# A change to a kernel

A Trainium2 kernel in raw Bass. Each change is traced through the code before it is run; then its result is given, and at the end why.

## The inputs

From the reference program:

~~~python
D_MODEL = 1024
BATCH = 1
SEQ = 2048
DEPTH = 1
DEC_BATCH = 8
DEC_SEQ = 8
PAST_LEN = 4096
PAGE_SIZE = 128
GLA_HEADS = 8
GLA_DK = 32
GLA_DV = 64
GLA_LOW_RANK = 16
GLA_GATE_NORM = 16.0
GLA_CHUNK = 64
SWA_HEADS = 8
SWA_KV_HEADS = 2
SWA_DIM = 64
WINDOW = 128
SWA_BLOCK = 128
MIX_WIDTH = GLA_HEADS * GLA_DV + SWA_HEADS * SWA_DIM
D_FF = -(-8 * D_MODEL // (3 * 256)) * 256
PLE_DIM = 256
EPS = 1e-6
IN_SPLITS = (GLA_HEADS * GLA_DK, GLA_HEADS * GLA_DK, GLA_HEADS * GLA_DV, GLA_HEADS * GLA_DV,
             GLA_LOW_RANK, SWA_HEADS * SWA_DIM, SWA_KV_HEADS * SWA_DIM, SWA_KV_HEADS * SWA_DIM)
D_IN = sum(IN_SPLITS)
kernel_name = "hymba_gla_swa_sink_alibi_decode_step"
_drawn_inputs = setup_inputs
def setup_inputs(seed: int = 0) -> dict:
    key = jax.random.key(seed)
    ks = jax.random.split(key, 24)
    f32 = jnp.float32
    def nrm(k, shape, scale):
        return jax.random.normal(k, shape, f32) * scale
    def gain(k, n):
        return 1.0 + 0.05 * jax.random.normal(k, (DEPTH, n), f32)
    w_buf = min(WINDOW, PAST_LEN)
    return {
        "x_prompt": nrm(ks[0], (BATCH, SEQ, D_MODEL), 1.0),
        "x_sample": nrm(ks[1], (DEC_BATCH, DEC_SEQ, D_MODEL), 1.0),
        "p_prompt": nrm(ks[2], (DEPTH, BATCH, SEQ, PLE_DIM), 1.0),
        "p_sample": nrm(ks[3], (DEPTH, DEC_BATCH, DEC_SEQ, PLE_DIM), 1.0),
        "state_gla": nrm(ks[4], (DEPTH, DEC_BATCH, GLA_HEADS, GLA_DK, GLA_DV), 0.5),
        "cache_swa_k": nrm(ks[5], (DEPTH, DEC_BATCH, w_buf, SWA_KV_HEADS, SWA_DIM), 1.0),
        "cache_swa_v": nrm(ks[6], (DEPTH, DEC_BATCH, w_buf, SWA_KV_HEADS, SWA_DIM), 1.0),
        "w_pre_mix": gain(ks[7], D_MODEL),
        "w_in": nrm(ks[8], (DEPTH, D_MODEL, D_IN), D_MODEL ** -0.5),
        "gla_gate_up": nrm(ks[9], (DEPTH, GLA_LOW_RANK, GLA_HEADS * GLA_DK), GLA_LOW_RANK ** -0.5),
        "gla_gate_b": nrm(ks[10], (DEPTH, GLA_HEADS * GLA_DK), 0.1),
        "gla_norm_w": gain(ks[11], GLA_DV),
        "swa_sinks": nrm(ks[12], (DEPTH, SWA_HEADS), 1.0),
        "w_out": nrm(ks[13], (DEPTH, MIX_WIDTH, D_MODEL), MIX_WIDTH ** -0.5),
        "w_post_mix": gain(ks[14], D_MODEL),
        "w_pre_ffn": gain(ks[15], D_MODEL),
        "w_gate": nrm(ks[16], (DEPTH, D_MODEL, D_FF), D_MODEL ** -0.5),
        "w_up": nrm(ks[17], (DEPTH, D_MODEL, D_FF), D_MODEL ** -0.5),
        "w_down": nrm(ks[18], (DEPTH, D_FF, D_MODEL), D_FF ** -0.5),
        "w_post_ffn": gain(ks[19], D_MODEL),
        "w_ple_gate": nrm(ks[20], (DEPTH, D_MODEL, D_MODEL), D_MODEL ** -0.5),
        "w_ple_proj": nrm(ks[21], (DEPTH, PLE_DIM, D_MODEL), PLE_DIM ** -0.5),
    }
def setup_inputs(seed=0):
    import zlib
    import numpy as np
    out = dict(_drawn_inputs(seed))
    spreads = {}
    factors = {'swa_sinks': 2.744}
    for name, (base, spread) in spreads.items():
        noise = np.random.default_rng([zlib.crc32(name.encode()), seed]).standard_normal(out[name].shape)
        drawn = base * np.exp(spread * noise) if base else spread * noise
        out[name] = __import__('jax').numpy.asarray(drawn.astype(out[name].dtype))
    for name, factor in factors.items():
        out[name] = (out[name] * factor).astype(out[name].dtype)
    return out
~~~

## The kernel

This version passes the check below. Parts that the changes do not touch are left out, as marked.

~~~python
from contextlib import ExitStack
import numpy as np
import concourse.bass as bass
from concourse import mybir
f32 = mybir.dt.float32
f32r = mybir.dt.float32r
u32 = mybir.dt.uint32
ACT = mybir.ActivationFunctionType
ALU = mybir.AluOpType
AX = mybir.AxisListType
P = 128
D_MODEL, SEQ, DEC_BATCH, DEC_SEQ, PLE_DIM, D_FF = 1024, 2048, 8, 8, 256, 2816
HEADS, DK, DV, LOW_RANK, KV_HEADS, SWA_DIM, WINDOW = 8, 32, 64, 16, 2, 64, 128
GATE_NORM, EPS = 16.0, 1e-6
CHUNKS = 4
PT = SEQ // CHUNKS
TILES = PT // P
DB = DEC_BATCH // CHUNKS
DT = DB * DEC_SEQ
T = PT + DT
H = T // 2
KM = D_MODEL // P
KF = D_FF // P // 2
KP = PLE_DIM // P
KVT = P + DT
SCALE_G = DK ** -0.5
SCALE_S = SWA_DIM ** -0.5
FAR = 1e32
NEG = -1e30
ZQ, ZK, ZV, ZSQ, ZSK, ZSV, ZO, ZN = 0, 2, 4, 8, 12, 13, 14, 18
LEVELS = 7
DEC_LEVELS = 3
SLOPES = [2.0 ** (-8.0 * (h + 1) / HEADS) for h in range(HEADS)]
PHASES = [("og", ZN - ZO, KM), ("z", ZO, KM), ("out", KM, KM), ("gu0", 2 * KF, KM), ("dn0", KM, KF),
          ("gu1", 2 * KF, KM), ("dn1", KM, KF),
          ("proj", 2, KM), ("ple", KM, KM)]
OG, ZZ, OUT, GU, PROJ, PLE = 0, 1, 2, 3, 7, 8
UNITS = sum(n for _, n, _ in PHASES)
PAIRS = UNITS // 2
PAIR0 = [sum(n for _, n, _ in PHASES[:i]) // 2 for i in range(len(PHASES) + 1)]
WCOLS = max(k for _, _, k in PHASES) * P
W_PRE, W_POST, W_FFN, W_PFFN, C_GB, C_HN, C_EPS, C_GN, N_COLS = \
    0, KM, 2 * KM, 3 * KM, 4 * KM, 4 * KM + 2, 4 * KM + 3, 4 * KM + 4, 4 * KM + 5
class Signal:
    def __init__(self, sem, chunk, first=0, unit=1):
        self.sem, self.chunk, self.first, self.unit = sem, chunk, first, unit
    def at(self, c, k):
        return c * (self.chunk * self.unit) + (k + self.first) * self.unit
class TileSignal:
    def __init__(self, sem, tile, dec, first=0):
        self.sem, self.tile, self.dec, self.first = sem, tile, dec, first
    def at(self, c, t, k):
        return c * (TILES * self.tile + self.dec) + t * self.tile + (k + self.first)
    def chunk_end(self, c):
        return self.at(c, TILES, self.dec)
def build(nc, A, O):
    ctx = ExitStack()
    with ctx:
        def sb(name, shape, dt=f32):
            return ctx.enter_context(nc.sbuf_tensor(name, shape, dt))
        def sem(name):
            return ctx.enter_context(nc.semaphore(name))
# ... lines 63 to 89 left out
        S = sb("S", [P, 2, 4 * DV])
        Sd = sb("Sd", [P, DB, 2, 4 * DV])
        kwin = sb("kwin", [P, 2, 2, P])
        kdec = sb("kdec", [P, DB, 2, P + DT])
        vsp = sb("vsp", [P, 2, 4 * DV])
        vdec = sb("vdec", [P, DB, 4 * DV])
        vpad = sb("vpad", [P, HEADS * P])
        ke2 = sb("ke2", [P, DB, 2, DT])
        st = sb("st", [P, 9, 16])
        st_dec = sb("st_dec", [P, 8])
        class Region:
            def __init__(self, offset, size):
                self.offset, self.size, self.used = offset, size, 0
            def put(self, name, shape, dt=f32, at=None):
                n = int(np.prod(shape[1:])) * 4
                o = self.used if at is None else at
                assert o + n <= self.size, (name, o + n, self.size)
                self.used = max(self.used, o + n)
                return nc.alloc_sbuf_tensor_at(name, shape, dt, offset=self.offset + o)
        free = nc.sbuf_base
        sz_a, sz_p, sz_f = 2 * KM * T * 4, 3 * KP * T * 4, 2 * KF * T * 4
# ... lines 111 to 118 left out
        qd = [ra.put(f"qd{i}", [P, 2, 4, P // 2]) for i in range(2)]
        A_t = ra.put("A_t", [P, HEADS, P])
        eg = ra.put("eg", [P, 2, P])
        ke = ra.put("ke", [P, 2, P])
# ... lines 123 to 127 left out
        gend = ra.put("gend", [P, 2, DB])
        pt = [ssq[:, 0:4 * P], sqt[:, 0, 0:4 * P], sqt[:, 1, 0:4 * P], pt3[:]]
        pt_dec = sqt[:, 0, 0:2 * P]
        o_sq = tmp_a
        od = rs[:, 0:4 * P]
        nrm = [tmp[:, i, :] for i in range(2)]
        scf = sc[:, :, :, :, :].rearrange("p m h g k -> p (m h g k)")
        rp = Region(free + sz_a, sz_p)
        p_raw = rp.put("p_raw", [P, KP, T])
        ph = rp.put("ph", [P, KP, T], f32r)
        pl = rp.put("pl", [P, KP, T], f32r)
        rp.used = 0
        zt = rp.put("zt", [P, ZO, P])
        qk = rp.put("qk", [P, 2, P])
        um = rp.put("um", [P, DB, 2, 4 * DV])
        rf = Region(free + sz_a + sz_p, sz_f)
        gh = rf.put("gh", [P, KF, T], f32r)
        gl = rf.put("gl", [P, KF, T], f32r)
        rf.used = 0
        z = rf.put("z", [P, ZN, T])
        G = rf.put("G", [P, 2, T])
        lr_t = rf.put("lr_t", [LOW_RANK, T])
        proj = rf.put("proj", [P, KM, T], at=0)
        ps = ctx.enter_context(nc.psum_tensor("ps", [P, 8, 512], f32))
        def acc(s):
            return ps[:, 2 * s:2 * s + 2, 0:H]
        PROJ_ACC = [4, 0, 2, 4, 0, 2, 4, 4]
        PROJ_PREV = {3: 0, 4: 1, 5: 2, 6: 3, 7: 6}
        def half2(ap):
            return ap.rearrange("p (a b) -> p a b", a=2)
        def at(tensor, i):
            return tensor[:, i, :] if isinstance(i, int) else \
                tensor[:, bass.ds(i, 1), :].rearrange("p u n -> p (u n)")
        first_in = sem("first_in")
        consts_in = sem("consts_in")
        consts_set = sem("consts_set")
        w_in = [sem(f"w_in{s}") for s in range(2)]
        w_hi = Signal(sem("w_hi"), UNITS)
        w_lo = Signal(sem("w_lo"), UNITS, 2)
        w_used = Signal(sem("w_used"), UNITS, 2)
        drained = [Signal(sem(f"drained{s}"), PAIRS, 1) for s in range(2)]
        x_in = [Signal(sem(f"x_in{s}"), KM // 2, unit=16) for s in range(2)]
        y_out = [Signal(sem(f"y_out{s}"), KM // 2, unit=16) for s in range(2)]
        p_in = Signal(sem("p_in"), 1, unit=16)
        p_hi = Signal(sem("p_hi"), 1)
        p_lo = Signal(sem("p_lo"), 1)
        sq_x = Signal(sem("sq_x"), KM)
        sq = Signal(sem("sq"), 3 * KM)
        ss = Signal(sem("ss"), 4 * (KM - 2))
        ss_mean = Signal(sem("ss_mean"), 4)
        rs_guess = Signal(sem("rs_guess"), 8)
        rs_newton = Signal(sem("rs_newton"), 12)
        a_hi = Signal(sem("a_hi"), 4 * KM)
        a_lo = Signal(sem("a_lo"), 4 * KM)
        branch = Signal(sem("branch"), 2 * KM)
# ... lines 183 to 196 left out
        L, LD = LEVELS, DEC_LEVELS
# ... lines 198 to 207 left out
        a_vt = TileSignal(sem("a_vt"), 2, 2)
        t_sc = TileSignal(sem("t_sc"), 4, 1)
        v_sc = TileSignal(sem("v_sc"), 9, 1)
        p_diff = TileSignal(sem("p_diff"), 2 * L, 2 * LD)
# ... lines 212 to 245 left out
        loads = [(head_w[:], A["head_w"]), (ident[:], A["ident"]),
# ... lines 247 to 249 left out
                 (sink_dec[:], A["sink_dec"])]
        zeroed = [S, Sd, kwin, kdec, vsp, vdec, vpad, ke2]
        N_SET = len(zeroed) + 5
        block = ctx.enter_context(nc.Block())
        W = {k: A[k].rearrange("u p n -> p u n") for k in ("w_z", "w_out", "w_gu", "w_dn", "w_proj", "w_ple")}
        SRC = {"og": ("w_z", ZO), "z": ("w_z", 0), "out": ("w_out", 0), "gu0": ("w_gu", 0), "gu1": ("w_gu", 2 * KF),
               "dn0": ("w_dn", 0), "dn1": ("w_dn", KM), "proj": ("w_proj", 0), "ple": ("w_ple", 0)}
        def following(i):
            return PHASES[(i + 1) % len(PHASES)]
        def columns(tensor, lo, hi, t, w):
            if isinstance(t, int):
                return tensor[:, lo:hi, t * P:t * P + w]
            return tensor[:, lo:hi, bass.ds(t * P, w)]
        def tokens(t):
            return slice(t * P, t * P + P) if isinstance(t, int) else bass.ds(t * P, P)
        def tile_loop(engine, edge, main):
            def w(t):
                return DT if isinstance(t, int) and t == TILES else P
            edge(0, P, None, None)
            with engine.Fori(0, TILES - 1) as t:
                main(t, P)
                edge(t + 1, P, t, P)
            for t in (TILES - 1, TILES):
                main(t, w(t))
                edge(*((t + 1, w(t + 1)) if t < TILES else (None, None)), t, w(t))
        def is_sample(t):
            return isinstance(t, int) and t == TILES
        def sample_spans(sample):
            return [(b, slice(DEC_SEQ * b, DEC_SEQ * b + DEC_SEQ)) for b in range(DB)] if sample else [(0, slice(0, P))]
        def split_blocks(ap, l):
            return ap.rearrange("p q (b two s) -> p q b two s", two=2, s=1 << l)
        def padded(ap):
            return ap.rearrange("p (j a d) -> p j a d", a=4, d=DV)[:, :, 0:4:3, :]
        @block.sync
        def _(sp):
            def load_unit(c, name, u, pair, s):
                key, off = SRC[name]
                n = A[key].shape[-1]
                sp.wait_ge(w_lo.sem, c * UNITS + pair * 2 + (s + 1))
                sp.dma_start(w_raw[s][:, 0:n], at(W[key], u + off)).then_inc(w_in[s], 16)
# ... lines 290 to 305 left out
        def _(gp):
# ... lines 307 to 313 left out
            def x_square(c, k):
                gp.wait_ge(x_in[k % 2].sem, x_in[k % 2].at(c, k // 2 + 1))
                if k >= 3:
                    gp.wait_ge(ss.sem, ss.at(c, k - 2))
                nc.gpsimd.tensor_tensor(sqt[:, k % 2, :] if k else ssq[:], x[:, k, :], x[:, k, :], ALU.mult
                                        ).then_inc(sq_x.sem, 1)
                if 1 <= k < KM - 1:
                    gp.wait_ge(sq_x.sem, sq_x.at(c, k + 1))
                    if k >= 2:
                        gp.wait_ge(ss.sem, ss.at(c, k - 1))
                    nc.gpsimd.tensor_tensor(ssq[:], ssq[:], sqt[:, k % 2, :], ALU.add).then_inc(ss.sem, 1)
            def add_squares(c, i):
                for k in range(1, KM - 1):
                    gp.wait_ge(sq.sem, sq.at(c, (i - 1) * KM + k + 1))
                    if k >= 2:
                        gp.wait_ge(ss.sem, ss.at(c, i * (KM - 2) + k - 1))
                    nc.gpsimd.tensor_tensor(ssq[:], ssq[:], sqt[:, k % 2, :], ALU.add).then_inc(ss.sem, 1)
            GP = nc.gpsimd
            def diff(c, t, w, l):
                s, e = 1 << l, split_blocks(e_lev[l % 2][:, :, 0:w], l)
                g = split_blocks(gt[:, :, 0:w], l)
                n = w // (2 * s)
                if l >= 2:
                    gp.wait_ge(v_lev.sem, v_lev.at(c, t, 3 * (l - 1)))
                left = g[:, :, :, 0, :]
                mid = g[:, :, :, 0, s - 1:s].broadcast_to([P, 2, n, s])
                GP.tensor_tensor(e[:, :, :, 0, :], mid, left, ALU.subtract).then_inc(p_diff.sem, 1)
                GP.tensor_tensor(e[:, :, :, 1, :], g[:, :, :, 1, :], mid, ALU.subtract).then_inc(p_diff.sem, 1)
            def tile_edge(c, t, w, before, wb):
                if t is not None:
                    if before is not None:
                        gp.wait_ge(a_eg.sem, a_eg.at(c, before, 3))
                        gp.wait_ge(v_lev.sem, v_lev.at(c, before, v_lev.tile))
                        gp.sem_inc(passed["pool"])
                    GP.tensor_copy(gt[:, :, 0:w], columns(G, 0, 2, t, w)).then_inc(p_gt.sem, 1)
                    gp.wait_ge(p_gt.sem, p_gt.at(c, t, 1))
                    diff(c, t, w, 0)
                    diff(c, t, w, 1)
                    for b, r in sample_spans(is_sample(t)):
                        GP.tensor_tensor(gend[:, :, b:b + 1], gt[:, :, r.stop - 1:r.stop],
                                         cols[:, C_GN:C_GN + 1].rearrange("p (a b) -> p a b", a=1)
                                         .broadcast_to([P, 2, 1]), ALU.mult).then_inc(p_gend.sem, 1)
                    gp.wait_ge(v_q.sem, v_q.at(c, t, 2))
                    GP.tensor_tensor(qk[:, :, 0:w], zt[:, ZQ:ZQ + 2, 0:w], zt[:, ZK:ZK + 2, 0:w], ALU.mult
                                     ).then_inc(p_qk.sem, 1)
                if before is not None:
                    sample = is_sample(before)
                    if sample:
                        gp.wait_ge(dec_in.sem, dec_in.at(c, 2 + DB + 4))
                    gp.wait_ge(v_u.sem, v_u.at(c, before, v_u.dec if sample else 1))
                    gp.wait_ge(t_o.sem, t_o.at(c, before, 1))
                    gp.sem_inc(passed["pool"])
                    for n, (b, r) in enumerate(sample_spans(sample)):
                        state = Sd[:, b, :, :] if sample else S[:, :, :]
                        decay = eg[:, :, r.stop - 1:r.stop].broadcast_to([P, 2, 4 * DV])
                        GP.tensor_tensor(state, state, decay, ALU.mult).then_inc(p_s.sem, 1)
                        gp.wait_ge(p_s.sem, p_s.at(c, before, 2 * n + 1))
                        gp.sem_inc(passed["pool"])
                        GP.tensor_tensor(state, state, um[:, b, :, :], ALU.add).then_inc(p_s.sem, 1)
                if t is not None and not is_sample(t):
                    gp.wait_ge(t_sc.sem, t_sc.at(c, t, 4))
                    gp.sem_inc(passed["pool"])
                    GP.tensor_copy(kwin[:, 0, :, :], kwin[:, 1, :, :]).then_inc(p_kshift.sem, 1)
                if t is not None:
                    gp.wait_ge(a_eg.sem, a_eg.at(c, t, a_eg.dec if is_sample(t) else 3))
                    if is_sample(t):
                        for b, r in sample_spans(True):
                            GP.tensor_tensor(ke2[:, b, :, r], zt[:, ZK:ZK + 2, r], ke[:, :, r], ALU.mult
                                             ).then_inc(p_qe.sem, 1)
                    else:
                        GP.tensor_tensor(ke[:, :, :], zt[:, ZK:ZK + 2, :], ke[:, :, :], ALU.mult).then_inc(p_qe.sem, 1)
                    diff(c, t, w, 2)
                if before is not None:
                    if not is_sample(before):
                        gp.wait_ge(t_pv.sem, t_pv.at(c, before, 1))
                        gp.sem_inc(passed["pool"])
                        GP.tensor_copy(vsp[:, 0, :], vsp[:, 1, :]).then_inc(p_vshift.sem, 1)
                    gp.wait_ge(v_rs.sem, v_rs.at(c, before, 4))
                    GP.tensor_tensor(columns(mix, 0, 4, before, wb), nrm[1][:, 0:4 * wb]
                                     .rearrange("p (j i) -> p j i", j=4), columns(z, ZO, ZO + 4, before, wb),
                                     ALU.mult).then_inc(p_gate.sem, 1)
            def tile_main(c, t, w):
                sample = is_sample(t)
                GP.tensor_tensor(qe[:, :, 0:w], zt[:, ZQ:ZQ + 2, 0:w], eg[:, :, 0:w], ALU.mult).then_inc(p_qe.sem, 1)
                for l in range(3, DEC_LEVELS if sample else LEVELS):
                    diff(c, t, w, l)
# ... lines 400 to 462 left out
        def _(act):
            A_ = nc.scalar.activation
            def split_hi(c, K, pair, s):
                act.wait_ge(w_in[s], c * (16 * PAIRS) + pair * 16 + 16)
                act.wait_ge(w_used.sem, c * UNITS + pair * 2 + (s + 1))
                A_(wh[s][:, 0:K * P], w_raw[s][:, 0:K * P], ACT.Copy).then_inc(w_hi.sem, 1)
            def units(c, i, work):
                _, n, K = PHASES[i]
                with act.Fori(0, n // 2 - 1) as j:
                    for s in range(2):
                        split_hi(c, K, j + (PAIR0[i] + 1), s)
                        work(j, s, j + PAIR0[i])
                split_hi(c, following(i)[2], PAIR0[i + 1], 0)
                for s in range(2):
                    work(n // 2 - 1, s, PAIR0[i + 1] - 1)
                split_hi(c, following(i)[2], PAIR0[i + 1], 1)
            def product_done(c, pair, s):
                act.wait_ge(w_used.sem, c * UNITS + pair * 2 + (s + 3))
            def both_drained(c, i):
                for s in range(2):
                    act.wait_ge(drained[s].sem, drained[s].at(c, PAIR0[i + 1]))
            def logs_and_exps():
                nc.scalar.preload_act_table_set("natural_log_exp_and_others")
            def first_guess(c, i):
                act.wait_ge(ss_mean.sem, ss_mean.at(c, i + 1))
                A_(half2(tmp_a[:]), ps[:, 6:8, 0:H], ACT.Ln, bias=cols[:, C_EPS:C_EPS + 1]).then_inc(rs_guess.sem, 1)
                act.wait_ge(rs_guess.sem, rs_guess.at(c, 2 * i + 1))
                A_(rs[:], tmp_a[:], ACT.Exp, scale=-0.5).then_inc(rs_guess.sem, 1)
            def square(c, i, k, src):
                if k >= 3:
                    act.wait_ge(ss.sem, ss.at(c, i * (KM - 2) + k - 2))
                A_(sqt[:, k % 2, :] if k else ssq[:], src, ACT.Square).then_inc(sq.sem, 1)
            def squares(c, i, phase):
                _, n, K = PHASES[phase]
                for j in range(n // 2):
                    last = j == n // 2 - 1
                    def split(s):
                        split_hi(c, following(phase)[2] if last else K, PAIR0[phase] + j + 1, s)
                    def tile(s):
                        act.wait_ge(drained[s].sem, drained[s].at(c, PAIR0[phase] + j + 1))
                        square(c, i, 2 * j + s, mix[:, 2 * j + s, :])
                    for step, s in ((split, 0), (tile, 0), (tile, 1), (split, 1)) if last \
                            else ((split, 0), (tile, 0), (split, 1), (tile, 1)):
                        step(s)
            def lev(c, t, w, l):
                act.wait_ge(p_diff.sem, p_diff.at(c, t, 2 * l + 2))
                A_(e_lev[l % 2][:, :, 0:w], e_lev[l % 2][:, :, 0:w], ACT.Exp, scale=1 / GATE_NORM
                   ).then_inc(a_lev.sem, 1)
            def tile_edge(c, t, w, before, wb):
                if t is not None:
# ... lines 513 to 522 left out
                    for g in range(2):
# ... lines 524 to 527 left out
                        else:
                            A_(kwin[r, 1, g, :], z[r, ZSK, tokens(t)], ACT.Copy).then_inc(a_stage.sem, 1)
                    lev(c, t, w, 0)
                    lev(c, t, w, 1)
# ... lines 532 to 534 left out
                if t is not None:
                    A_(zt[:, ZV:ZV + 4, 0:w], columns(z, ZV, ZV + 4, t, w), ACT.Copy).then_inc(a_stage.sem, 1)
                    A_(zt[:, ZSV:ZSV + 1, 0:w], columns(z, ZSV, ZSV + 1, t, w), ACT.Copy).then_inc(a_stage.sem, 1)
                    act.wait_ge(p_gend.sem, p_gend.at(c, t, p_gend.dec if sample else 1))
                    act.wait_ge(p_s.sem, p_s.at(c, t, 0))
# ... lines 540 to 572 left out
            def tile_main(c, t, w):
# ... lines 574 to 594 left out
                def normalise(m):
                    for g in range(2):
                        A_(sc[:, m, :, g, :], sc[:, m, :, g, :], ACT.Copy, scale=st[:, 8, 2 * m + g:2 * m + g + 1]
                           ).then_inc(a_norm.sem, 1)
                def by_key(hf):
                    if hf == 0:
                        act.wait_ge(t_pt.sem, t_pt.at(c, t, 1))
                    for i in (2 * hf, 2 * hf + 1):
                        A_(pt[i], ps[:, 4 + i, :], ACT.Copy).then_inc(a_pt.sem, 1)
                normalise(0)
                lev(c, t, w, 4)
# ... lines 606 to 653 left out
                    def gu_work(j, s, pair):
                        if s == 0:
                            act.wait_ge(drained[0].sem, c * PAIRS + pair + 2)
                            A_(tmp[:, 0, :], tmp[:, 0, :], ACT.Silu).then_inc(sig.sem, 1)
                        else:
                            act.wait_ge(prod.sem, c * prod.chunk + j + (KF * f + 1))
                            A_(at(gh, j), tmp[:, 1, :], ACT.Copy).then_inc(gu_hi.sem, 1)
# ... lines 661 to 668 left out
                def proj_move(m):
                    if m % 4 == 3:
                        act.wait_ge(w_used.sem, c * UNITS + PAIR0[PROJ] * 2 + (m // 4 + 3))
                    else:
                        act.wait_ge(t_proj.sem, t_proj.at(c, m - m // 4 + 1))
                    b = PROJ_ACC[m]
                    A_(half2(proj[:, m, :]), ps[:, b:b + 2, 0:H], ACT.Copy).then_inc(proj_out.sem, 1)
# ... lines 676 to 690 left out
                def ple_work(j, s, pair):
                    product_done(c, pair, s)
                    act.wait_ge(res.sem, c * res.chunk + j * 2 + (2 * KM + s - 1))
                    A_(half2(tmp[:, s, :]), acc(s), ACT.Sigmoid).then_inc(drained[s].sem, 1)
                units(c, PLE, ple_work)
        @block.vector
        def _(dve):
            V = nc.vector
            def split_lo(c, K, pair, s):
                dve.wait_ge(w_hi.sem, c * UNITS + pair * 2 + (s + 1))
                V.tensor_tensor(wl[s][:, 0:K * P], w_raw[s][:, 0:K * P], wh[s][:, 0:K * P].bitcast(f32),
                                ALU.subtract).then_inc(w_lo.sem, 1)
            def units(c, i, work):
                _, n, K = PHASES[i]
                with dve.Fori(0, n // 2 - 1) as j:
                    for s in range(2):
                        split_lo(c, K, j + (PAIR0[i] + 1), s)
                        work(j, s, j + PAIR0[i])
                split_lo(c, following(i)[2], PAIR0[i + 1], 0)
                for s in range(2):
                    work(n // 2 - 1, s, PAIR0[i + 1] - 1)
                split_lo(c, following(i)[2], PAIR0[i + 1], 1)
            def product_done(c, pair, s):
                dve.wait_ge(w_used.sem, c * UNITS + pair * 2 + (s + 3))
            def newton(c, i):
                steps = (
                    lambda: V.tensor_tensor(tmp_a[:], rs[:], rs[:], ALU.mult),
                    lambda: V.scalar_tensor_tensor(half2(tmp_a[:]), ps[:, 6:8, 0:H], cols[:, C_EPS:C_EPS + 1],
                                                   half2(tmp_a[:]), ALU.add, ALU.mult),
                    lambda: V.scalar_tensor_tensor(rs[:], tmp_a[:], -3.0, rs[:], ALU.add, ALU.mult))
                dve.wait_ge(rs_guess.sem, rs_guess.at(c, 2 * i + 2))
                for n, step in enumerate(steps):
                    step().then_inc(rs_newton.sem, 1)
                    dve.wait_ge(rs_newton.sem, rs_newton.at(c, 3 * i + n + 1))
            def normed(dst, src, part=slice(0, P)):
                return V.scalar_tensor_tensor(dst, src, -0.5, half2(rs[part, :]), ALU.mult, ALU.mult)
            def lo(c, a0, k, src):
                dve.wait_ge(a_hi.sem, a_hi.at(c, a0 + k + 1))
                V.tensor_tensor(al[:, k, :], src, ah[:, k, :].bitcast(f32), ALU.subtract).then_inc(a_lo.sem, 1)
            def lo_weighted(c, a0, k, wcol):
                dve.wait_ge(a_hi.sem, a_hi.at(c, a0 + k + 1))
                V.scalar_tensor_tensor(al[:, k, :], x[:, k, :], cols[:, wcol + k:wcol + k + 1],
                                       ah[:, k, :].bitcast(f32), ALU.mult, ALU.subtract).then_inc(a_lo.sem, 1)
            def add_branch(c, n0, r0, wcol, then):
                for k in range(KM):
                    if k >= 2:
                        dve.wait_ge(res.sem, res.at(c, r0 + k - 1))
                    V.scalar_tensor_tensor(tmp[:, k % 2, :], mix[:, k, :], cols[:, wcol + k:wcol + k + 1], rs[:],
                                           ALU.mult, ALU.mult).then_inc(branch.sem, 1)
                    dve.wait_ge(branch.sem, branch.at(c, n0 + k + 1))
                    V.tensor_tensor(x[:, k, :], x[:, k, :], tmp[:, k % 2, :], ALU.add).then_inc(res.sem, 1)
                    if k:
                        then(k - 1)
                then(KM - 1)
            def decay(c, t, w, l):
# ... lines 746 to 750 left out
                if l == 0:
                    dve.wait_ge(v_q.sem, v_q.at(c, t, 2))
                V.tensor_tensor(kd[l % 2][:, :, 0:w], zt[:, ZK:ZK + 2, 0:w], e_lev[l % 2][:, :, 0:w], ALU.mult
                                ).then_inc(v_lev.sem, 1)
                if l == 0:
# ... lines 756 to 761 left out
            def tile_edge(c, t, w, before, wb):
                if t is not None:
                    V.tensor_scalar(zt[:, ZQ:ZQ + 2, 0:w], columns(z, ZQ, ZQ + 2, t, w), SCALE_G, None, ALU.mult
                                    ).then_inc(v_q.sem, 1)
                    V.tensor_copy(zt[:, ZK:ZK + 2, 0:w], columns(z, ZK, ZK + 2, t, w)).then_inc(v_q.sem, 1)
                    dve.wait_ge(v_q.sem, v_q.at(c, t, 1))
                    for q in range(2):
                        V.tensor_tensor(
                            qm[:, q, :, 0:w], zt[:, ZQ + q:ZQ + q + 1, 0:w].broadcast_to([P, 4, w]),
                            head_mask[:, :].rearrange("p (h a) -> p h a", a=1).broadcast_to([P, 4, w]),
                            ALU.mult).then_inc(v_q.sem, 1)
                    decay(c, t, w, 0)
                if before is not None:
                    dve.wait_ge(t_o.sem, t_o.at(c, before, 1))
                    V.tensor_tensor(od[:, 0:4 * wb], od[:, 0:4 * wb], ps[:, 0, 0:4 * wb], ALU.add).then_inc(v_o.sem, 1)
                if t is not None:
                    scores(c, t, w)
                if before is not None:
                    mean, o = ps[:, 0, 0:4 * wb], od[:, 0:4 * wb]
                    r_, h_ = nrm[0][:, 0:4 * wb], nrm[1][:, 0:4 * wb]
                    steps = (
                        lambda: V.tensor_tensor(h_, r_, r_, ALU.mult),
                        lambda: V.scalar_tensor_tensor(h_, mean, cols[:, C_EPS:C_EPS + 1], h_, ALU.add, ALU.mult),
                        lambda: V.scalar_tensor_tensor(r_, h_, -3.0, r_, ALU.add, ALU.mult),
                        lambda: V.scalar_tensor_tensor(h_, o, cols[:, C_HN:C_HN + 1], r_, ALU.mult, ALU.mult))
                    dve.wait_ge(a_rs.sem, a_rs.at(c, before, 2))
                    for n, step in enumerate(steps):
                        step().then_inc(v_rs.sem, 1)
                        dve.wait_ge(v_rs.sem, v_rs.at(c, before, n + 1))
                    dve.sem_inc(passed["dve"])
            def scores(c, t, w):
                if is_sample(t):
                    dve.wait_ge(t_sc.sem, t_sc.at(c, t, 1))
                    V.tensor_tensor(scf[:, 0:P + DT], ps[:, 4, 0:P + DT], bias_dec[:], ALU.add).then_inc(v_sc.sem, 1)
                    dve.wait_ge(v_sc.sem, v_sc.at(c, t, 1))
                    V.reduce_max(st_dec[:, 0:1], scf[:, 0:P + DT], AX.X).then_inc(v_max.sem, 1)
                    dve.wait_ge(v_max.sem, v_max.at(c, t, 1))
                    V.tensor_tensor(st_dec[:, 5:6], st_dec[:, 0:1], sink_dec[:], ALU.max).then_inc(v_max.sem, 1)
                    dve.wait_ge(v_max.sem, v_max.at(c, t, 2))
                    V.tensor_scalar(st_dec[:, 1:2], st_dec[:, 5:6], -1.0, None, ALU.mult).then_inc(v_max.sem, 1)
                    V.tensor_tensor(st_dec[:, 2:3], sink_dec[:], st_dec[:, 5:6], ALU.subtract).then_inc(v_max.sem, 1)
                    return
                for m in range(4):
                    dve.wait_ge(t_sc.sem, t_sc.at(c, t, m + 1))
                    for g in range(2):
                        V.scalar_tensor_tensor(
                            sc[:, m, :, g, :], dist[:, :, :], -SLOPES[4 * g + m],
                            ps[:, 4 + m, :].rearrange("p (h g k) -> p h g k", h=2, g=2)[:, :, g, :],
                            ALU.mult, ALU.add).then_inc(v_sc.sem, 1)
                dve.wait_ge(v_sc.sem, v_sc.at(c, t, 8))
                V.tensor_copy(dist[:, 0, :], dist_prev[:]).then_inc(v_sc.sem, 1)
                V.reduce_max(st[:, 0, :], scf.rearrange("p (a k) -> p a k", k=P), AX.X).then_inc(v_max.sem, 1)
                dve.wait_ge(v_max.sem, v_max.at(c, t, 1))
                mx = st[:, 0, :].rearrange("p (m h g) -> p m h g", h=2, g=2)
                V.tensor_tensor(st[:, 1, 0:8].rearrange("p (m g) -> p m g", g=2), mx[:, :, 0, :], mx[:, :, 1, :],
                                ALU.max).then_inc(v_max.sem, 1)
                dve.wait_ge(v_max.sem, v_max.at(c, t, 2))
                V.tensor_tensor(st[:, 2, 0:8], st[:, 1, 0:8], sinks[:], ALU.max).then_inc(v_max.sem, 1)
                dve.wait_ge(v_max.sem, v_max.at(c, t, 3))
                V.tensor_scalar(st[:, 3, 0:8], st[:, 2, 0:8], -1.0, None, ALU.mult).then_inc(v_max.sem, 1)
                V.tensor_tensor(st[:, 4, 0:8], sinks[:], st[:, 2, 0:8], ALU.subtract).then_inc(v_max.sem, 1)
            def tile_main(c, t, w):
                sample = is_sample(t)
                levels = DEC_LEVELS if sample else LEVELS
                def put(l):
                    s, n = 1 << l, w >> (l + 1)
                    dve.wait_ge(t_lev.sem, t_lev.at(c, t, l + 1))
                    if l:
                        dve.wait_ge(v_put.sem, v_put.at(c, t, l))
                    dve.sem_inc(passed["dve"])
                    V.copy_predicated(
                        split_blocks(A_t[0:w, :, 0:w], l)[:, :, :, 1, :],
                        lev_mask[0:w, l:l + 1, 0:w // 2].rearrange("p h (b s) -> p h b s", s=s)
                        .broadcast_to([w, 8, n, s]),
                        ps[0:w, (l + 1) % 2, 0:4 * w].rearrange("p (h b s) -> p h b s", h=8, s=s)
                    ).then_inc(v_put.sem, 1)
                dve.wait_ge(t_diag.sem, t_diag.at(c, t, 1))
                dve.wait_ge(a_stage.sem, a_stage.at(c, t, 4))
                V.tensor_tensor(od[:, 0:4 * w].rearrange("p (j i) -> p j i", j=4),
                                ps[:, 0, 0:4 * w].rearrange("p (j i) -> p j i", j=4),
                                zt[:, ZV:ZV + 4, 0:w], ALU.mult).then_inc(v_diag.sem, 1)
                if sample:
                    V.memset(A_t[0:w, :, 0:w], 0.0).then_inc(v_zero.sem, 1)
                    dve.wait_ge(v_zero.sem, v_zero.at(c, 2))
                for l in range(1, levels):
# ... lines 847 to 868 left out
            for b in zeroed:
                V.memset(b[:] if len(b.shape) == 2 else b[(slice(None),) * len(b.shape)], 0.0).then_inc(consts_set, 1)
            dve.wait_ge(first_in, 16 * len(first_loads))
            dve.wait_ge(consts_set, N_SET - 4)
# ... lines 873 to 887 left out
            with dve.Fori(0, CHUNKS) as c:
# ... lines 889 to 891 left out
                dve.wait_ge(lr_sum.sem, lr_sum.at(c, 1))
                normed(half2(lr_t[:]), ps[0:LOW_RANK, 4:6, 0:H], slice(0, LOW_RANK)).then_inc(lr_got.sem, 1)
                def z_work(phase, z0):
                    def work(j, s, pair):
                        product_done(c, pair, s)
                        normed(half2(at(z, j * 2 + (z0 + s))), acc(s)).then_inc(drained[s].sem, 1)
                    units(c, phase, work)
# ... lines 899 to 919 left out
                dve.sem_inc(passed["dve"])
                V.memset(A_t[:, :, :], 0.0).then_inc(v_zero.sem, 1)
                dve.wait_ge(v_zero.sem, v_zero.at(c, 1))
                dve.sem_inc(passed["dve"])
# ... lines 924 to 926 left out
                def out_work(j, s, pair):
                    product_done(c, pair, s)
                    V.tensor_copy(half2(at(mix, j * 2 + s)), acc(s)).then_inc(drained[s].sem, 1)
# ... lines 930 to 954 left out
                    def down_work(j, s, pair):
                        product_done(c, pair, s)
                        dst = half2(at(mix, j * 2 + s))
                        if f == 0:
                            V.tensor_copy(dst, acc(s)).then_inc(drained[s].sem, 1)
                        else:
                            V.tensor_tensor(dst, dst, acc(s), ALU.add).then_inc(drained[s].sem, 1)
# ... lines 962 to 967 left out
                def ple_work(j, s, pair):
                    dve.wait_ge(drained[s].sem, c * PAIRS + pair + 2)
                    V.tensor_tensor(tmp[:, s, :], tmp[:, s, :], at(proj, j * 2 + s), ALU.mult).then_inc(gated.sem, 1)
                    dve.wait_ge(gated.sem, c * KM + j * 2 + (s + 1))
                    dst = at(x, j * 2 + s)
                    V.tensor_tensor(dst, dst, tmp[:, s, :], ALU.add).then_inc(res.sem, 1)
                units(c, PLE, ple_work)
        @block.tensor
        def _(pe):
            MM = nc.tensor.matmul
            def three_pass(out, k, K, whi, wlo, xhi, xlo, first):
                last = None
                for n_pass, (w_, x_) in enumerate(((whi, xhi), (whi, xlo), (wlo, xhi))):
                    for n in range(2):
                        last = MM(out[:, n, :], w_, x_[:, n * H:(n + 1) * H], start=(first and n_pass == 0),
                                  stop=(k == K - 1 and n_pass == 2))
                return last
            def unit(c, s, pair, K, hi, lo_, ready=None):
                pe.wait_ge(w_lo.sem, c * UNITS + pair * 2 + (s + 3))
                pe.wait_ge(drained[s].sem, c * PAIRS + pair + 1)
                for k in range(K):
                    if ready:
                        ready(k)
                    last = three_pass(acc(s), k, K, wh[s][:, k * P:(k + 1) * P], wl[s][:, k * P:(k + 1) * P],
                                      hi[:, k, :], lo_[:, k, :], k == 0)
                return last
            def units(c, i, hi, lo_, K, ready=None, after_first=None):
                _, n, _ = PHASES[i]
                def pair(j, ready):
                    for s in range(2):
                        last = unit(c, s, j + PAIR0[i], K, hi, lo_, ready if s == 0 else None)
                        last.then_inc(w_used.sem, 1)
                        if ready and s == 0 and after_first:
                            after_first()
                if ready:
                    pair(0, ready)
                with pe.Fori(1 if ready else 0, n // 2) as j:
                    pair(j, None)
            def split(c, i):
                def ready(k):
                    pe.wait_ge(a_lo.sem, a_lo.at(c, i * KM + k + 1))
                return ready
            def mean(c, i, parts=(False, True)):
                for last_tile in parts:
                    if not last_tile:
                        pe.wait_ge(ss.sem, ss.at(c, (i + 1) * (KM - 2)))
                    elif i == 0:
                        pe.wait_ge(sq_x.sem, sq_x.at(c, KM))
                    else:
                        pe.wait_ge(sq.sem, sq.at(c, i * KM))
                    for n in range(2):
                        src = sqt[:, 1, n * H:(n + 1) * H] if last_tile else ssq[:, n * H:(n + 1) * H]
                        last = MM(ps[:, 6 + n, 0:H], mean_w[:], src, start=not last_tile, stop=last_tile)
                if parts[-1]:
                    last.then_inc(ss_mean.sem, 1)
            def level(c, t, w, l):
                rt = w // 2
                pe.wait_ge(v_lev.sem, v_lev.at(c, t, 3 * l + 3))
                if l == 1:
                    pe.wait_ge(v_diag.sem, v_diag.at(c, t, 1))
                elif l:
                    pe.wait_ge(v_put.sem, v_put.at(c, t, l - 1))
                for q in range(2):
                    last = MM(ps[0:w, (l + 1) % 2, q * 4 * rt:(q + 1) * 4 * rt].rearrange("p (h i) -> p h i", h=4),
                              kd[l % 2][:, q, 0:w], qd[l % 2][:, q, :, 0:rt], start=True, stop=True)
                last.then_inc(t_lev.sem, 1)
            def window_out(c, t, hf):
                if hf == 0:
                    pe.wait_ge(v_u.sem, v_u.at(c, t, 1))
                pe.wait_ge(a_pt.sem, a_pt.at(c, t, 2 * hf + 2))
                for g in range(2):
                    i = 2 * hf + g
                    last = MM(ps[:, 2, :], vsp[:, hf, g * P:(g + 1) * P], pt[i], start=(i == 0), stop=(i == 3))
                if hf:
                    last.then_inc(t_pv.sem, 1)
            def tile_edge(c, t, w, before, wb):
                if t is not None:
                    pe.wait_ge(a_stage.sem, a_stage.at(c, t, 3))
                    if is_sample(t):
                        for b in range(DB):
                            for g in range(2):
                                i = 32 * (2 * b + g)
                                last = MM(ps[i:i + 32, 4, 0:P + DT], zt[:, ZSQ, 32 * b:32 * b + 32], kdec[:, b, g, :],
                                          start=True, stop=True)
                    else:
                        for m in range(4):
                            last = MM(ps[:, 4 + m, :], zt[:, ZSQ + m, :],
                                      kwin[:, :, :, :].rearrange("p h g k -> p (h g k)"), start=True, stop=True)
                            if m < 3:
                                last.then_inc(t_sc.sem, 1)
                    last.then_inc(t_sc.sem, 1)
                    level(c, t, w, 0)
                if before is not None:
                    pe.wait_ge(a_sq.sem, a_sq.at(c, before, 1))
                    MM(ps[:, 0, 0:4 * wb], head_w[:], o_sq[:, 0:4 * wb], start=True, stop=True).then_inc(t_hn.sem, 1)
                    if not is_sample(before):
                        window_out(c, before, 0)
                        window_out(c, before, 1)
            def tile_main(c, t, w):
                sample = is_sample(t)
                spans = range(DB) if sample else range(1)
                def by_key(m0):
                    pe.wait_ge(a_norm.sem, a_norm.at(c, t, 2 * m0 + 4))
                    for i in range(4):
                        hf, g = divmod(i, 2)
                        for m in (m0, m0 + 1):
                            last = nc.tensor.transpose(ps[:, 4 + i, m * P:(m + 1) * P], sc[:, m, hf, g, :], ident[:])
                    if m0:
                        last.then_inc(t_pt.sem, 1)
                pe.wait_ge(p_qk.sem, p_qk.at(c, t, 1))
                pe.wait_ge(v_rs.sem, v_rs.at(c, t, -2))
                for jj in range(2):
                    last = MM(ps[:, 0, 0:4 * w].rearrange("p (q j i) -> p q j i", q=2, j=2)[:, :, jj, :],
                              block_mask[:, jj * P:(jj + 1) * P], qk[:, :, 0:w], start=True, stop=True)
                last.then_inc(t_diag.sem, 1)
                level(c, t, w, 1)
                pe.wait_ge(a_stage.sem, a_stage.at(c, t, 5))
                pe.wait_ge(a_pv.sem, a_pv.at(c, t, 0))
                for j in range(4):
                    nc.tensor.transpose(ps[0:w, 2, j * P:(j + 1) * P], zt[:, ZV + j, 0:w], ident[:])
                nc.tensor.transpose(ps[0:w, 3, 0:P], zt[:, ZSV, 0:w], ident[:]).then_inc(t_vt.sem, 1)
                pe.wait_ge(p_qe.sem, p_qe.at(c, t, DB if sample else 1))
                pe.wait_ge(a_vt.sem, a_vt.at(c, t, 2))
# ... lines 1091 to 1097 left out
                for b in spans:
                    for q in range(2):
                        last = MM(ps[:, 2 + b, q * 4 * DV:(q + 1) * 4 * DV], ktok[0:w, b, q * P:(q + 1) * P],
                                  padded(vpad[0:w, q * 4 * P:(q + 1) * 4 * P]), start=True, stop=True)
                    last.then_inc(t_u.sem, 1)
                if sample:
# ... lines 1104 to 1107 left out
                    pe.wait_ge(a_pt.sem, a_pt.at(c, t, 2))
                    for b in range(DB):
                        out = ps[:, 2, 32 * b:32 * b + 32]
                        for g in range(2):
                            i = 32 * (2 * b + g)
                            MM(out, vdec[:, b, g * P:(g + 1) * P], pt_dec[:, i:i + 32], start=(g == 0), stop=False)
                            last = MM(out, vsp[0:DT, 1, g * P:(g + 1) * P], pt_dec[0:DT, P + i:P + i + 32],
                                      start=False, stop=(g == 1))
                    last.then_inc(t_pv.sem, 1)
                else:
                    level(c, t, w, 3)
                    by_key(0)
                    level(c, t, w, 4)
                    by_key(2)
                    level(c, t, w, 5)
                    level(c, t, w, 6)
                pe.wait_ge(v_put.sem, v_put.at(c, t, DEC_LEVELS if sample else LEVELS))
                pe.wait_ge(p_qe.sem, p_qe.at(c, t, p_qe.dec if sample else 2))
                pe.wait_ge(p_s.sem, p_s.at(c, t, 0))
                for j in range(4):
                    out = ps[:, 0, j * w:(j + 1) * w]
                    q = j // 2
                    for hh in range(2):
                        h = 2 * j + hh
                        MM(out, vpad[0:w, h * P:(h + 1) * P], A_t[0:w, h, 0:w], start=(hh == 0), stop=False)
                    r = slice((j % 2) * P, (j % 2) * P + P)
                    if sample:
                        for b in range(DB):
                            last = MM(out[:, DEC_SEQ * b:DEC_SEQ * b + DEC_SEQ], Sd[:, b, q, r],
                                      qe[:, q, DEC_SEQ * b:DEC_SEQ * b + DEC_SEQ], start=False, stop=(b == DB - 1))
                    else:
                        last = MM(out, S[:, q, r], qe[:, q, :], start=False, stop=True)
                last.then_inc(t_o.sem, 1)
            pe.wait_ge(consts_set, N_SET)
            with pe.Fori(0, CHUNKS) as c:
                for k in range(KM):
                    split(c, 0)(k)
                    last = three_pass(ps[0:LOW_RANK, 4:6, 0:H], k, KM, lrh[:, k, :], lrl[:, k, :],
                                      ah[:, k, :], al[:, k, :], k == 0)
                last.then_inc(lr_sum.sem, 1)
                mean(c, 0)
                units(c, OG, ah, al, KM)
                pe.wait_ge(lr_got.sem, lr_got.at(c, 1))
                for q in range(2):
                    for n in range(2):
                        last = MM(ps[:, 4 + 2 * q + n, 0:H], gate_up[:, q * P:(q + 1) * P], lr_t[:, n * H:(n + 1) * H],
                                  start=True, stop=True)
                last.then_inc(gate_sum.sem, 1)
                units(c, ZZ, ah, al, KM)
# ... lines 1157 to 1164 left out
                    def ready(k):
                        pe.wait_ge(gu_lo.sem, gu_lo.at(c, f * KF + k + 1))
                    units(c, GU + 1 + 2 * f, gh, gl, KF, ready=ready)
                pe.wait_ge(p_lo.sem, p_lo.at(c, 1))
                mean(c, 3, (False,))
                for m in range(KM):
                    s = m // 4
# ... lines 1172 to 1178 left out
                    for k in range(KP):
                        col = slice((m % 4 * KP + k) * P, (m % 4 * KP + k + 1) * P)
                        last = three_pass(ps[:, b:b + 2, 0:H], k, KP, wh[s][:, col], wl[s][:, col],
                                          ph[:, k, :], pl[:, k, :], k == 0)
                    last.then_inc((w_used if m % 4 == 3 else t_proj).sem, 1)
                    if m == 1:
                        mean(c, 3, (True,))
                units(c, PLE, ah, al, KM, ready=split(c, 3))
def constants():
# ... lines 1188 to 1203 left out
    for b in range(DB):
        for g in range(2):
            for m in range(4):
                for i in range(DEC_SEQ):
                    d = P + i - np.arange(P)
                    bias_dec[b, g, m, i, :P] = np.where(d < WINDOW, -SLOPES[4 * g + m] * d, NEG)
                    for j in range(i + 1):
                        bias_dec[b, g, m, i, P + DEC_SEQ * b + j] = -SLOPES[4 * g + m] * (i - j)
    return {
        "mean_w": np.full((P, P), 1 / D_MODEL, np.float32),
        "head_w": (part[:, None] // DV == part[None] // DV).astype(np.float32) / DV,
# ... lines 1215 to 1223 left out
def kernel(**inputs):
# ... lines 1225 to 1227 left out
    def by_chunk(prompt, sample):
        F = prompt.shape[-1]
        both = np.concatenate([prompt.reshape(CHUNKS, PT, F), sample.reshape(CHUNKS, DT, F)], 1)
        return np.ascontiguousarray(both.reshape(CHUNKS, T, F // P, P).transpose(3, 0, 2, 1)).reshape(P, -1)
    def as_units(w):
        K, M = w.shape
        return np.ascontiguousarray(w.reshape(K // P, P, M // P, P).transpose(2, 1, 0, 3)).reshape(M // P, P, K)
    def per_tile(v):
        return v.reshape(-1, P).T
# ... lines 1237 to 1248 left out
    arrays = {
# ... lines 1250 to 1259 left out
        "cols": np.concatenate([per_tile(a["w_pre_mix"][0]), per_tile(a["w_post_mix"][0]), per_tile(a["w_pre_ffn"][0]),
                                per_tile(a["w_post_ffn"][0]), per_tile(a["gla_gate_b"][0]),
                                np.tile(a["gla_norm_w"][0], 2)[:, None], np.full((P, 1), EPS, np.float32),
# ... lines 1263 to 1276 left out
    ins = {k[3:]: nc.dram_tensor(k, v.shape, mybir.dt.from_np(v.dtype), kind="ExternalInput").ap()
           for k, v in arrays.items()}
    outs = {k: nc.dram_tensor(f"out_{k}", s, f32, kind="ExternalOutput").ap() for k, s in outputs.items()}
# ... lines 1280 to 1294 left out
~~~

## The check

Each version is built for the chip and then run in the instruction-level simulator with its race detector on. The run must end, and the outputs must be finite and agree with the reference within bounds. A version can fail by a data race, a semaphore race, a deadlock, NaN or inf, wrong values, a read of memory that it has not written, or a refusal by the build. The simulator fills memory that was never written with NaN and refuses most reads of bytes that still belong to an earlier tile.

## Change 1, to the kernel above

~~~diff
--- before.py
+++ after.py
@@ -155,6 +155,9 @@
         PROJ_PREV = {3: 0, 4: 1, 5: 2, 6: 3, 7: 6}
         def half2(ap):
             return ap.rearrange("p (a b) -> p a b", a=2)
+        def score_bank(m, g):
+            n = 2 * P * (m % 2)
+            return ps[:, 4 + 2 * g + m // 2, n:n + 2 * P].rearrange("p (h k) -> p h k", h=2)
         def at(tensor, i):
             return tensor[:, i, :] if isinstance(i, int) else \
                 tensor[:, bass.ds(i, 1), :].rearrange("p u n -> p (u n)")
@@ -806,7 +809,7 @@
                     for g in range(2):
                         V.scalar_tensor_tensor(
                             sc[:, m, :, g, :], dist[:, :, :], -SLOPES[4 * g + m],
-                            ps[:, 4 + m, :].rearrange("p (h g k) -> p h g k", h=2, g=2)[:, :, g, :],
+                            score_bank(m, g),
                             ALU.mult, ALU.add).then_inc(v_sc.sem, 1)
                 dve.wait_ge(v_sc.sem, v_sc.at(c, t, 8))
                 V.tensor_copy(dist[:, 0, :], dist_prev[:]).then_inc(v_sc.sem, 1)
@@ -1036,8 +1039,9 @@
                     pe.wait_ge(v_u.sem, v_u.at(c, t, 1))
                 pe.wait_ge(a_pt.sem, a_pt.at(c, t, 2 * hf + 2))
                 for g in range(2):
-                    i = 2 * hf + g
-                    last = MM(ps[:, 2, :], vsp[:, hf, g * P:(g + 1) * P], pt[i], start=(i == 0), stop=(i == 3))
+                    r = slice(DV * g, DV * g + DV)
+                    last = MM(ps[r, 2, :], vsp[:, hf, g * P + DV * g:g * P + DV * g + DV], pt[2 * hf + g],
+                              start=(hf == 0), stop=(hf == 1))
                 if hf:
                     last.then_inc(t_pv.sem, 1)
             def tile_edge(c, t, w, before, wb):
@@ -1051,8 +1055,9 @@
                                           start=True, stop=True)
                     else:
                         for m in range(4):
-                            last = MM(ps[:, 4 + m, :], zt[:, ZSQ + m, :],
-                                      kwin[:, :, :, :].rearrange("p h g k -> p (h g k)"), start=True, stop=True)
+                            for g in range(2):
+                                r = slice(DV * g, DV * g + DV)
+                                last = MM(score_bank(m, g), zt[r, ZSQ + m, :], kwin[r, :, g, :], start=True, stop=True)
                             if m < 3:
                                 last.then_inc(t_sc.sem, 1)
                     last.then_inc(t_sc.sem, 1)
@@ -1129,7 +1134,8 @@
                     q = j // 2
                     for hh in range(2):
                         h = 2 * j + hh
-                        MM(out, vpad[0:w, h * P:(h + 1) * P], A_t[0:w, h, 0:w], start=(hh == 0), stop=False)
+                        MM(out[DV * hh:DV * hh + DV, :], vpad[0:w, h * P + DV * hh:h * P + DV * hh + DV],
+                           A_t[0:w, h, 0:w], start=True, stop=False)
                     r = slice((j % 2) * P, (j % 2) * P + P)
                     if sample:
                         for b in range(DB):
~~~

### Trace

1. Hunks, in order.
   - (a) New helper `score_bank(m, g)`: bank `4 + 2*g + m//2`, columns `256*(m%2)` to `+256`, viewed as `[P, 2, 128]`.
   - (b) DVE `scores` reads `score_bank(m, g)` instead of half of bank `4 + m`; the waits on `t_sc` are untouched.
   - (c) `window_out` writes partitions `64g:64g+64` of bank 2, with 64 columns of `vsp` and start on hf 0 for each g.
   - (d) PE scores become two matmuls per m with K = 64, from partitions `64g:64g+64` of `zt` and `kwin`, into `score_bank(m, g)`.
   - (e) The `A_t` products in `tile_main` write 64 partitions of bank 0 each, both with `start=True`.

2. Layout of (a) by hand. For g = 0: m = 0 gives bank 4, columns 0-255; m = 1 gives bank 4, columns 256-511; m = 2 gives bank 5, columns 0-255; m = 3 gives bank 5, columns 256-511. For g = 1 the banks are 6, 6, 7, 7 with the same columns. Each matmul has 256 fp32 columns, so it stays inside one 2 KiB bank. The eight regions are disjoint and cover banks 4-7 once.

3. Does (d) compute the same numbers? The staging line `A_(kwin[r, 1, g, :], z[r, ZSK, tokens(t)], ACT.Copy)` writes only part of the partitions for each g. `kwin` is in `zeroed`, and `kwin[:, 0]` is a copy of `kwin[:, 1]`. The assignment of `r` is in a left-out part of tile_edge. If `r` is `64g:64g+64`, the dropped rows are zeros and the result is unchanged. The moving operand is `[64, 2, 128]`, the output is `[128, 2, 128]`, and the stationary operand is `[64, 128]`. Both SBUF operands start at partition 0 or 64, a legal row tile. The value rests on that unseen `r`, though the zero padding fits it.

4. Do two row tiles meet in one PSUM bank in (d)? Rows 0-63 go only to banks 4 and 5, and rows 64-127 only to banks 6 and 7. PE is therefore clean against itself here, which closes the row-tile rule.

5. Do the start flags in (d) destroy anything? The m = 1 matmul into bank 4 has `start=True` and clears the bits of the whole bank, but the m = 0 product is already finished by one start-and-stop matmul. Only bits are cleared, not data. The m = 0 values stay intact.

6. Who reads banks 4-7 while PE is still issuing scores? On PE, the first m runs `MM(score_bank(0,0), ...)` into bank 4, then `MM(score_bank(0,1), ...)` into bank 6, and `if m < 3: last.then_inc(t_sc.sem, 1)` raises `t_sc` to `at(c, t, 1)`. With no wait, PE goes on to m = 1: bank 4 columns 256-511, then bank 6 columns 256-511. On DVE, m = 0 has `dve.wait_ge(t_sc.sem, t_sc.at(c, t, m + 1))`, which is `at(c, t, 1)`. It then reads bank 4 columns 0-255 and bank 6 columns 0-255 on all 128 partitions.

7. Is anything there to keep the m = 0 reads and the m = 1 writes apart? The PE loop contains no `wait_ge`; the only one before it is `pe.wait_ge(a_stage.sem, a_stage.at(c, t, 3))`. DVE's wait for m = 0 is met before the m = 1 matmuls have finished. So the read of bank 4 and the write of bank 4 are unordered in both directions. The bytes differ (columns 0-255 against 256-511), but bank and quadrants are the same. The Trainium skill's PSUM page states that a TensorE write and a VectorE read in one bank × quadrant at once collide even at disjoint columns, that the hardware does not arbitrate, and that guarding must be by bank × quadrant.

8. Did the earlier layout have this? There m = 0 used bank 4, m = 1 bank 5, m = 2 bank 6 and m = 3 bank 7, so DVE read bank 4 while PE wrote bank 5. The per-m increments of `t_sc` were safe because each m owned a bank. The change pairs m = 0 with 1 and m = 2 with 3 and leaves those increments in place.

9. The other m values. For m = 1, DVE waits for 2 and reads banks 4 and 6 while PE writes banks 5 and 7, which is fine. For m = 2, DVE waits for 3 and reads banks 5 and 7 while PE's m = 3 writes them: the same overlap. For m = 3 the count is 4 and PE moves on to `level(c, t, w, 0)` in bank 1, which is fine. So every prompt tile has two conflicting pairs, from t = 0 of chunk 0 on. At t = 0 DVE may arrive late because of `decay`, but no semaphore ties PE's next matmul to that. The sample tile uses bank 4 alone with one increment, and is untouched.

10. (c): `vsp` has 256 columns per hf. For g = 0 the slice is columns 0-63, for g = 1 it is 192-255. `vsp` is zeroed; its padded form suggests that only these are filled, though the staging copy is left out. The order is hf 0 g 0 (start, partitions 0-63), hf 0 g 1 (start, partitions 64-127), then hf 1 g 0 and g 1 accumulating. The second start clears only quadrants 2 and 3, so the sum in quadrants 0 and 1 survives. `t_pv` still follows the last matmul, and matmuls complete in program order.

11. (e): for h = 2j the slice is columns `256j` to `256j+63`; for h = 2j+1 it starts at `(2j+1)*128 + 64 = 256j + 192`. These are the a = 0 and a = 3 blocks that `padded` selects. The hh = 1 start clears quadrants 2 and 3 only, then writes them. The following `S[:, q, r]` matmul with `start=False` finds bits set on all four quadrants for these columns and adds. The next j clears bits of finished columns, without touching data. For the sample, w = 16 and each `Sd` product covers 8 of the 16 written columns. This holds too.

12. Weighing. Hunks (c) and (e) hold, and (d) gives the right arithmetic if the unseen `r` matches the padding. The fault met first is in the first prompt tile: PE's m = 1 scores write banks 4 and 6 while DVE, released by `t_sc` = 1, reads m = 0 from those banks. The m = 2 and m = 3 pair repeats it in banks 5 and 7. The bytes are disjoint, so the finding depends on the conflict being judged by bank, which the check names as a kind of race. The forecast is a PSUM bank conflict reported as a data race.

Verdict before the run: it fails with a data race (chance of passing: 17 in 100).

### Result

The version failed with a data race.

~~~text
PsumBankConflict: PSUM bank conflict (core 0): DVE READ(ps) and the earlier PE WRITE(ps) both use PSUM bank 4, partitions 0-31, and nothing orders them: the earlier instruction is PE instruction #923 and engine DVE is only synchronized with PE instructions through #922.
Prior Instruction I-4345 :  PE Matmult out=[dt.float32@ps_set+2304:[[4096, 128], [1, 256]]] in=[dt.float32@kwin_set:[[512, 64], [256, 2], [1, 128]], dt.float32@zt_70_set+1152:[[1792, 64], [1, 128]]] start_tensor_calc=True stop_tensor_calc=True tile_size=(64, 128) tile_position=(0, 0) 
Current Instruction I-2788 : DVE TensorScalarPtr wait:S[t_sc]>=R[DVE_tmp_2785] out=[dt.float32@sc_64_set:[[2048, 128], [256, 2], [1, 128]]] in=[dt.float32@dist_set:[[256, 128], [1, 256]], -0.5, dt.float32@ps_set+2048:[[4096, 128], [1, 256]]] op0=AluOpType.mult reverse0=False op1=AluOpType.add reverse1=False apply_transpose=False is_tensor_scalar_addr=False is_scalar_tensor_tensor=True is_tensor_tensor_scan=False negate_second_output=False  update:S[v_sc]++1
~~~

## Trying a fix

Steps 6 to 9 found it. PE #923 is the m = 1, g = 0 product at `ps_set+2304`, and DVE's m = 0 read at `ps_set+2048` is ordered only through #922, though both use bank 4. DVE must wait for each bank pair's second product.

~~~diff
--- before.py
+++ after.py
@@ -806,5 +806,5 @@
                     return
                 for m in range(4):
-                    dve.wait_ge(t_sc.sem, t_sc.at(c, t, m + 1))
+                    dve.wait_ge(t_sc.sem, t_sc.at(c, t, m // 2 * 2 + 2))
                     for g in range(2):
                         V.scalar_tensor_tensor(
~~~

The wait counts become 2, 2, 4, 4. When DVE reads banks 4 and 6, PE can only be writing 5 and 7 or, later, bank 1. No increment changes, and PE waits on nothing from DVE inside the score loop, so totals and deadlock freedom stand. What remains is a fault hidden until now in the half-height products of `window_out` and `A_t`, or in the unseen `r`; both look sound. Chance of passing: 88 in 100.

The patched version passed the check.

The run confirms that the new counts remove the bank conflict; no chip run was made. The patch cures the fault and gives up only DVE's m = 0 and m = 2 reads beside PE's m = 1 and m = 3 products. The forecast's "only be writing 5 and 7 or, later, bank 1" is false: for the tile before, the `head_w` product can also write bank 0 and `window_out` bank 2. Its view of the unseen `r` was a guess, and hunks (c) and (e) were not tested alone.

## Why change 1 failed

The deciding rule, from the Trainium skill's PSUM page, goes by bank × quadrant: disjoint columns do not keep a TensorE write and a VectorE read apart. Before the change `ps[:, 4 + m, :]` gave each m its own bank, which protected the same increments. The fault is real: a chip would be harmed by the overlap, since the page gives error 1004 and mostly wrong data for colliding reads.

The trace in hindsight. The forecast before the first run was right, and step 7 decided it; steps 2, 6, 8 and 9 supply the bank map, the counts and the old layout. One clause of step 12 is false: the check names a data race and a semaphore race, not a bank conflict, and it is the message that shows the detector judging by bank. Step 3 rested on the left-out `r` of the staging copy, and step 10 on the left-out `vsp` copy. The patched version keeps hunks (c), (d) and (e), so in the simulator its outputs agree with the reference within bounds. The second pair, m = 2 and m = 3 in banks 5 and 7, was not reported before the stop; the wait for 4 covers it.

To carry over. When a change packs PSUM outputs that had one bank each into shared banks, recount every per-output increment against the new bank map: a reader released after the first output must not read a 32-partition quadrant of a bank while the TensorEngine still writes that quadrant of it, even at other columns.
